# Interleaving query projections with score groups for the single-tile passes, and splitting the start-up loads of activations and norm gains over separate semaphores

A Trainium2 kernel in raw Bass, reviewed for correctness before it was run.

## The reference

~~~python
import jax, jax.numpy as jnp
from jax import lax
import numpy as np
D_MODEL = 1024
BATCH = 1
SEQ = 256
DEPTH = 2
DEC_BATCH = 8
DEC_SEQ = 4
PAST_LEN = 2048
PAGE_SIZE = 128
N_MIXERS = 2
N_A_LAYERS = (DEPTH + 1) // 2
N_B_LAYERS = DEPTH // 2
CHUNK = 128
D_A = 2 * D_MODEL
N_GROUPS_A = 8
D_GROUP_A = D_A // N_GROUPS_A
D_B = D_MODEL
CONV_W = 3
PEER_HEADS = 8
N_KEYS = 128
N_EXPERTS = N_KEYS * N_KEYS
D_QUERY = 256
D_HALF = D_QUERY // 2
TOPK_HALF = 16
TOPK = 16
PEER_BLOCK = 256
EPS = 1e-6
kernel_name = "hybrid_gmlp_shortconv_peer_step"
def rms_norm(x, g):
    xf = x.astype(jnp.float32)
    y = xf * lax.rsqrt(jnp.mean(xf * xf, axis=-1, keepdims=True) + EPS)
    return (y * g.astype(jnp.float32)).astype(x.dtype)
def layer_norm(x, g, b):
    xf = x.astype(jnp.float32)
    mu = jnp.mean(xf, axis=-1, keepdims=True)
    var = jnp.mean(jnp.square(xf - mu), axis=-1, keepdims=True)
    y = (xf - mu) * lax.rsqrt(var + EPS)
    return (y * g.astype(jnp.float32) + b.astype(jnp.float32)).astype(x.dtype)
def chunk_mlp_mixer(x, w_in, ln_g, ln_b, w_s, b_s, w_out):
    bsz, s_len, _ = x.shape
    L = min(s_len, CHUNK)
    C = s_len // L
    z = jax.nn.gelu(x @ w_in)
    u, v = jnp.split(z, 2, axis=-1)
    v = layer_norm(v, ln_g, ln_b)
    mask = jnp.tril(jnp.ones((L, L), dtype=bool))
    ws = jnp.where(mask[None], w_s[:, :L, :L], 0).astype(v.dtype)
    vc = v.reshape(bsz, C, L, N_GROUPS_A, D_GROUP_A)
    bias = jnp.transpose(b_s[:, :L]).astype(v.dtype)
    mixed = jnp.einsum('gij,bcjgd->bcigd', ws, vc) + bias[None, None, :, :, None]
    y = (u * mixed.reshape(bsz, s_len, D_A)) @ w_out
    return y, v
def short_conv_mixer(x, buf, w_in, conv_w, w_out):
    s_len = x.shape[1]
    b_gate, c_gate, h = jnp.split(x @ w_in, 3, axis=-1)
    z = c_gate * h
    zp = jnp.concatenate([buf.astype(z.dtype), z], axis=1)
    conv = sum(conv_w[k] * zp[:, k:k + s_len] for k in range(CONV_W))
    y = (b_gate * conv) @ w_out
    return y, zp[:, s_len:]
def peer_ffn(h, w_query, sub_keys, expert_u, expert_v):
    n_tok = h.shape[0]
    n_blk = -(-n_tok // PEER_BLOCK)
    hp = jnp.pad(h, ((0, n_blk * PEER_BLOCK - n_tok), (0, 0))).reshape(n_blk, PEER_BLOCK, D_MODEL)
    def block(xb):
        q = (xb @ w_query).reshape(PEER_BLOCK, PEER_HEADS, 2, D_HALF)
        s = jnp.einsum('thpd,hpkd->thpk', q.astype(jnp.float32), sub_keys.astype(jnp.float32))
        sv, si = lax.top_k(s, TOPK_HALF)
        cand = sv[:, :, 0, :, None] + sv[:, :, 1, None, :]
        cv, ci = lax.top_k(cand.reshape(PEER_BLOCK, PEER_HEADS, TOPK_HALF * TOPK_HALF), TOPK)
        i1 = jnp.take_along_axis(si[:, :, 0], ci // TOPK_HALF, axis=-1)
        i2 = jnp.take_along_axis(si[:, :, 1], ci % TOPK_HALF, axis=-1)
        idx = i1 * N_KEYS + i2
        g = jax.nn.softmax(cv, axis=-1)
        u_sel = expert_u[idx]
        a = jax.nn.gelu(jnp.einsum('thkd,td->thk', u_sel, xb))
        return jnp.einsum('thk,thkd->td', g.astype(a.dtype) * a, expert_v[idx])
    out = lax.map(block, hp)
    return out.reshape(n_blk * PEER_BLOCK, D_MODEL)[:n_tok]
def setup_inputs(seed: int = 0) -> dict:
    key = jax.random.key(seed)
    ks = jax.random.split(key, 20)
    f32 = jnp.float32
    nrm = lambda k, shape, scale: jax.random.normal(k, shape, f32) * scale
    return {
        "x_prompt": nrm(ks[0], (BATCH, SEQ, D_MODEL), 1.0),
        "x_sample": nrm(ks[1], (DEC_BATCH, DEC_SEQ, D_MODEL), 1.0),
        "state_conv": nrm(ks[2], (N_B_LAYERS, DEC_BATCH, CONV_W - 1, D_B), 0.5),
        "norm_mix": 1.0 + nrm(ks[3], (DEPTH, D_MODEL), 0.02),
        "norm_ffn": 1.0 + nrm(ks[4], (DEPTH, D_MODEL), 0.02),
        "norm_final": 1.0 + nrm(ks[5], (D_MODEL,), 0.02),
        "a_w_in": nrm(ks[6], (N_A_LAYERS, D_MODEL, 2 * D_A), D_MODEL ** -0.5),
        "a_ln_g": 1.0 + nrm(ks[7], (N_A_LAYERS, D_A), 0.02),
        "a_ln_b": nrm(ks[8], (N_A_LAYERS, D_A), 0.02),
        "a_w_s": nrm(ks[9], (N_A_LAYERS, N_GROUPS_A, CHUNK, CHUNK), CHUNK ** -0.5),
        "a_b_s": 1.0 + nrm(ks[10], (N_A_LAYERS, N_GROUPS_A, CHUNK), 0.02),
        "a_w_out": nrm(ks[11], (N_A_LAYERS, D_A, D_MODEL), D_A ** -0.5),
        "b_w_in": nrm(ks[12], (N_B_LAYERS, D_MODEL, 3 * D_B), D_MODEL ** -0.5),
        "b_conv_w": nrm(ks[13], (N_B_LAYERS, CONV_W, D_B), CONV_W ** -0.5),
        "b_w_out": nrm(ks[14], (N_B_LAYERS, D_B, D_MODEL), D_B ** -0.5),
        "peer_w_query": nrm(ks[15], (DEPTH, D_MODEL, PEER_HEADS * D_QUERY), D_MODEL ** -0.5),
        "peer_sub_keys": nrm(ks[16], (DEPTH, PEER_HEADS, 2, N_KEYS, D_HALF), D_HALF ** -0.5),
        "peer_expert_u": nrm(ks[17], (DEPTH, N_EXPERTS, D_MODEL), D_MODEL ** -0.5),
        "peer_expert_v": nrm(ks[18], (DEPTH, N_EXPERTS, D_MODEL), 0.5 * PEER_HEADS ** -0.5),
    }
def reference(x_prompt, x_sample, state_conv, norm_mix, norm_ffn, norm_final,
              a_w_in, a_ln_g, a_ln_b, a_w_s, a_b_s, a_w_out,
              b_w_in, b_conv_w, b_w_out,
              peer_w_query, peer_sub_keys, peer_expert_u, peer_expert_v):
    xp, xs = x_prompt, x_sample
    n_prompt_tok = BATCH * SEQ
    v_rows_sample, conv_prompt, conv_sample = [], [], []
    for i in range(DEPTH):
        j = i // N_MIXERS
        hp = rms_norm(xp, norm_mix[i])
        hs = rms_norm(xs, norm_mix[i])
        if i % N_MIXERS == 0:
            yp, _ = chunk_mlp_mixer(hp, a_w_in[j], a_ln_g[j], a_ln_b[j], a_w_s[j], a_b_s[j], a_w_out[j])
            ys, vs = chunk_mlp_mixer(hs, a_w_in[j], a_ln_g[j], a_ln_b[j], a_w_s[j], a_b_s[j], a_w_out[j])
            v_rows_sample.append(vs)
        else:
            zero_buf = jnp.zeros((BATCH, CONV_W - 1, D_B), hp.dtype)
            yp, bp = short_conv_mixer(hp, zero_buf, b_w_in[j], b_conv_w[j], b_w_out[j])
            ys, bs = short_conv_mixer(hs, state_conv[j], b_w_in[j], b_conv_w[j], b_w_out[j])
            conv_prompt.append(bp)
            conv_sample.append(bs)
        xp = xp + yp
        xs = xs + ys
        tok = jnp.concatenate([rms_norm(xp, norm_ffn[i]).reshape(-1, D_MODEL),
                               rms_norm(xs, norm_ffn[i]).reshape(-1, D_MODEL)], axis=0)
        f = peer_ffn(tok, peer_w_query[i], peer_sub_keys[i], peer_expert_u[i], peer_expert_v[i])
        xp = xp + f[:n_prompt_tok].reshape(xp.shape)
        xs = xs + f[n_prompt_tok:].reshape(xs.shape)
    y_prompt = rms_norm(xp, norm_final)
    y_sample = rms_norm(xs, norm_final)
    return (y_prompt, y_sample, jnp.stack(v_rows_sample), jnp.stack(conv_prompt), jnp.stack(conv_sample))
_drawn_inputs = setup_inputs
def setup_inputs(seed=0):
    import zlib
    import numpy as np
    out = dict(_drawn_inputs(seed))
    spreads = {}
    factors = {'norm_ffn': 3.031, 'norm_final': 7.282, 'a_ln_g': 2.82, 'a_ln_b': 4.316}
    for name, (base, spread) in spreads.items():
        noise = np.random.default_rng([zlib.crc32(name.encode()), seed]).standard_normal(out[name].shape)
        drawn = base * np.exp(spread * noise) if base else spread * noise
        out[name] = __import__('jax').numpy.asarray(drawn.astype(out[name].dtype))
    for name, factor in factors.items():
        out[name] = (out[name] * factor).astype(out[name].dtype)
    return out
~~~

## The kernel before

This version passed the check below.

Parts that the change does not touch are left out, as marked.

~~~python
from contextlib import ExitStack
import numpy as np
import concourse.bass as bass
from concourse import mybir
F32 = mybir.dt.float32
U32 = mybir.dt.uint32
ALU = mybir.AluOpType
ACT = mybir.ActivationFunctionType
AX_X = mybir.AxisListType.X
P = 128
D = 1024
KD = D // P
DA = 2 * D
KA = DA // P
LAYERS = 2
NT = 3
ROWS = [128, 128, 32]
COL = [0, 128, 256]
LCOL = [0, 0, 128]
TOK = 288
PASSES = [(0, (0,)), (0, (1, 2)), (1, (0,)), (1, (1, 2))]
WIDTH = [128, 160, 128, 160]
MAXW = max(WIDTH)
SB, SS = 8, 4
HEADS, NKEYS, TOPK = 8, 128, 16
HP = 2 * HEADS
EXPERTS = NKEYS * NKEYS
GROUPS = 8
EPS = 1e-6
WCOLS = 512
HALF = 8
URING, VRING = 8, 4
FOLD = P // 32
HEADS_OF = [HEADS, HEADS, HEADS // FOLD]
HEAD0 = [0, HEADS_OF[0], HEADS_OF[0] + HEADS_OF[1]]
LAYER_HEADS = sum(HEADS_OF)
NEG = -3.0e38
LAYER_CHUNKS = [
# ... lines 39 to 45 left out
CHUNKS = LAYER_CHUNKS[0] + LAYER_CHUNKS[1]
LAYER_CHUNK0 = [0, len(LAYER_CHUNKS[0])]
PASS_CHUNK0 = [sum(len(LAYER_CHUNKS[l]) for l, _ in PASSES[:n]) for n in range(len(PASSES))]
ROOTS = ([("mix", 0, t) for t in range(NT)] + [("ln", 0, 0), ("ffn", 0, 0), ("ln", 0, 1), ("ln", 0, 2),
         ("ffn", 0, 1), ("ffn", 0, 2), ("mix", 1, 0), ("ffn", 1, 0), ("mix", 1, 1), ("mix", 1, 2),
         ("ffn", 1, 1), ("ffn", 1, 2)] + [("final", 1, t) for t in range(NT)])
NORMS = [("mix", 0, 0), ("mix", 0, 1), ("mix", 0, 2), ("ffn", 0, 0), ("ffn", 0, 1), ("ffn", 0, 2),
         ("mix", 1, 0), ("ffn", 1, 0), ("mix", 1, 1), ("mix", 1, 2), ("ffn", 1, 1), ("ffn", 1, 2)]
def plan_groups():
    order = []
    for n, (l, tiles) in enumerate(PASSES):
        if n == 3:
            order += [("fold", 0, c) for c in range(2)]
        order += [("xT", l, "mix", t, j) for t in tiles for j in range(2)]
        if l == 0:
            order += [("v", c, t) for c in range(4) for t in tiles]
            order += [("u", n, b) for b in range(KA)]
            order += [("mix", n, b) for b in range(KA)]
        else:
            order += [("bch", n, b) for b in range(3 * KD)]
        order += [("out", l, c, t) for c in range(2) for t in tiles]
        order += [("xT", l, "ffn", t, j) for t in tiles for j in range(2)]
        order += [("q", n, b) for b in range(HP)]
        order += [("s", l, t, j) for t in tiles for j in range(4)]
    order += [("fold", 1, c) for c in range(2)]
    groups, ranks, last, turn, banks = {}, {"vector": 0, "scalar": 0, "scores": 0}, {}, 0, 8
    for i, key in enumerate(order):
        if key[0] == "s":
            b, who, banks = (0 if key[2] == 1 else 4) + key[3], "scores", 4
        else:
            b, who = turn % banks, "vector" if key[0] in ("out", "fold") else "scalar"
            turn += 1
        ranks[who] += 1
        groups[key] = (i, b, who, ranks[who], last.get(b))
        last[b] = key
    return groups
def trunk(nc, x_tok, w_chunks, gains, ln_gain, ln_bias, w_s, b_s, conv_w, conv_state, sub_keys,
          expert_u, expert_v, ident_c, iota_c, fold_c, tril_c, smask_c,
          y_tok, v_rows, conv_prompt, conv_sample):
    G = plan_groups()
    with ExitStack() as ctx:
        def sb(name, shape, dt=F32):
            return ctx.enter_context(nc.sbuf_tensor(name, shape, dt))
        def sem(name):
            return ctx.enter_context(nc.semaphore(name))
        x = [sb(f"x{t}", [P, D]) for t in range(NT)]
        xn = [sb(f"xn{t}", [P, D]) for t in range(NT)]
        acc2 = sb("acc2", [P, D])
        xT = sb("xT", [P, KD, TOK])
# ... lines 95 to 97 left out
        arena = sb("arena", [P, KA * MAXW + 2 * DA + 2 * DA])
        qT = sb("qT", [P, HP, MAXW])
        keys = sb("keys", [P, HP, NKEYS])
        gain = sb("gain", [P, 2, D])
        wsm = sb("wsm", [P, GROUPS, P])
        ws2 = sb("ws2", [32, GROUPS, SS])
# ... lines 104 to 115 left out
        csn = sb("csn", [P, KD, SB, 2])
        stats = sb("stats", [P, NT, 4, 6])
        mv = sb("mv", [P, NT, 2])
        root = sb("root", [P, NT])
        rstd = sb("rstd", [P, NT])
        msq = sb("msq", [P, NT])
        idx = sb("idx", [P, NT, HEADS * TOPK], U32)
        gate = sb("gate", [P, NT, HEADS * TOPK])
        idx2 = sb("idx2", [P, HEADS_OF[2] * TOPK], U32)
        gate2 = sb("gate2", [P, HEADS_OF[2] * TOPK])
# ... lines 126 to 130 left out
        work = pick[:, :, :].rearrange("p a b -> p (a b)")
        sh = work[:, 0:4 * NKEYS].rearrange("p (a b) -> p a b", b=NKEYS)
        cand = work[:, 4 * NKEYS:8 * NKEYS].rearrange("p (m a b) -> p m a b", a=TOPK, b=TOPK)
        tv = sb("tv", [P, 4, TOPK])
        ti = sb("ti", [P, 4, TOPK], U32)
# ... lines 136 to 150 left out
        mT = arena[:, o:o + KA * MAXW].rearrange("p (b t) -> p b t", t=MAXW)
        o = KD * MAXW
        cT, hT, bT, gT = (arena[:, m * o:(m + 1) * o].rearrange("p (k t) -> p k t", t=MAXW) for m in range(4))
        bchT = arena[:, 0:3 * o].rearrange("p (b t) -> p b t", t=MAXW)
        o *= 4
        zP = arena[:, o:o + KD * 258].rearrange("p (k t) -> p k t", t=258)
        o += KD * 258
        zS = arena[:, o:o + KD * SB * 6].rearrange("p (k b s) -> p k b s", b=SB, s=6)
        psum = ctx.enter_context(nc.psum_tensor("psum", [P, 8 * 512], F32))
        def bank(key, n=512, rows=P, at=0):
            b = G[key][1]
            return psum[0:rows, b * 512 + at:b * 512 + at + n]
        x_landed, const_landed, ln_landed = sem("x_landed"), sem("const_landed"), sem("ln_landed")
        gain_landed, keys_landed = sem("gain_landed"), sem("keys_landed")
        ws2_landed, ident_landed = sem("ws2_landed"), sem("ident_landed")
        w_landed = [sem(f"w_landed{r}") for r in range(2)]
        w_used = sem("w_used")
        group_done = sem("group_done")
        vector_read, scalar_read = sem("vector_read"), sem("scalar_read")
        scores_copied = sem("scores_copied")
        step = sem("step")
        xn_ready = sem("xn_ready")
        root_asked, root_taken = sem("root_asked"), sem("root_taken")
        v_normed, ws_ready, gated = sem("v_normed"), sem("ws_ready"), sem("gated")
        routed = sem("routed")
        xn2_spread, idx2_ready = sem("xn2_spread"), sem("idx2_ready")
        staged = sem("staged")
        granted, granted_act, granted_dve = sem("granted"), sem("granted_act"), sem("granted_dve")
        u_landed = [sem(f"u_landed{r}") for r in range(URING)]
        v_landed = [sem(f"v_landed{r}") for r in range(VRING)]
        u_used, v_used = sem("u_used"), sem("v_used")
        exp_done, w_ready = sem("exp_done"), sem("w_ready")
        gelu_half_done, gelu_done = sem("gelu_half_done"), sem("gelu_done")
        y_ready, conv_ready = sem("y_ready"), sem("conv_ready")
        v_rows_out, conv_out, y_out = sem("v_rows_out"), sem("conv_out"), sem("y_out")
        N_CONST = 8
        block = ctx.enter_context(nc.Block())
        def route_index(l, t):
            return (l * NT + t) * HEADS
        def head_index(l, t):
            return l * LAYER_HEADS + HEAD0[t]
        def wait_group(e, key):
            e.wait_ge(group_done, G[key][0] + 1)
        @block.sync
        def _(sp):
            sp.dma_start(x[0][:, :], x_tok[0:P, :]).then_inc(x_landed, 16)
            sp.dma_start(gain[:, 0, :], gains[0:1, :].partition_broadcast(P)).then_inc(gain_landed, 16)
            sp.dma_start(ident[:, :], ident_c).then_inc(ident_landed, 16)
            for r in range(2):
                sp.dma_start(wring[:, r, :, :], w_chunks[r]).then_inc(w_landed[r], 16)
            for t in (1, 2):
                sp.dma_start(x[t][0:ROWS[t], :], x_tok[COL[t]:COL[t] + ROWS[t], :]).then_inc(x_landed, 16)
            for n, (l, _) in enumerate(PASSES):
                used, first = PASS_CHUNK0[n], LAYER_CHUNK0[l]
                if n == 2:
                    sp.wait_ge(group_done, G[("s", 0, 2, 3)][0] + 1)
                    sp.dma_start(gain[:, 0, :], gains[2:3, :].partition_broadcast(P)).then_inc(gain_landed, 16)
                    sp.dma_start(gain[:, 1, :], gains[3:4, :].partition_broadcast(P)).then_inc(gain_landed, 16)
                    sp.dma_start(keys[:, :, :], sub_keys[1]).then_inc(keys_landed, 16)
                with sp.Fori(1 if n == 0 else 0, len(LAYER_CHUNKS[l]) // 2) as i:
                    for r in range(2):
                        sp.wait_ge(w_used, used + 2 * i + r - 1)
                        sp.dma_start(wring[:, r, :, :], w_chunks[first + 2 * i + r]).then_inc(w_landed[r], 16)
            sp.wait_ge(group_done, G[("s", 1, 2, 3)][0] + 1)
            sp.dma_start(gain[:, 0, :], gains[4:5, :].partition_broadcast(P)).then_inc(gain_landed, 16)
            for t in range(NT):
                sp.wait_ge(y_ready, t + 1)
                sp.dma_start(y_tok[COL[t]:COL[t] + ROWS[t], :], xn[t][0:ROWS[t], :]).then_inc(y_out, 16)
            sp.wait_ge(y_out, 16 * NT)
        @block.gpsimd
        def _(pool):
            def half(l, t, hf, i, u, vv):
                H, g0 = HEADS_OF[t], head_index(l, t)
                source = idx2[:, :] if t == 2 else idx[:, t, :]
                if u and t < 2 and hf == 0:
                    pool.wait_ge(routed, route_index(l, t) + i + 1)
# ... lines 227 to 233 left out
                if u and not vv:
                    count = 1 + hf
                elif u:
                    count = 4 + (i - 1) * 4 + hf * 2
                else:
                    count = 2 + (H - 1) * 4 + hf + 1
                pool.wait_ge(staged, 4 * g0 + count)
                pool.sem_inc(granted, 1)
                for k in range(HALF):
# ... lines 243 to 260 left out
            for l in range(LAYERS):
                for t in range(NT):
                    if t == 2:
                        pool.wait_ge(idx2_ready, l + 1)
                    H = HEADS_OF[t]
                    for hf in range(2):
                        half(l, t, hf, 0, True, False)
                    for hf in range(2):
                        half(l, t, hf, 1, True, True)
                    if H > 2:
                        with pool.Fori(2, H) as i:
                            for hf in range(2):
                                half(l, t, hf, i, True, True)
                    for hf in range(2):
                        half(l, t, hf, H, False, True)
        @block.tensor
        def _(pe):
            def open_group(key):
                before = G[key][4]
                if before is None:
                    return
                _, _, who, rank, _ = G[before]
                if who == "scores":
                    pe.wait_ge(scores_copied, route_index(before[1], before[2]) + 2 * before[3] + 2)
                else:
                    pe.wait_ge(vector_read if who == "vector" else scalar_read, rank)
            def scalar_has_read(key):
                pe.wait_ge(scalar_read, G[key][3])
            def transposes(l, which, tiles):
                for t in tiles:
                    pe.wait_ge(xn_ready, NORMS.index((which, l, t)) + 1)
                    for j in range(2):
                        key = ("xT", l, which, t, j)
                        open_group(key)
                        r = ROWS[t]
                        for m in range(4):
                            c = (4 * j + m) * P
                            last = nc.tensor.transpose(bank(key, r, at=m * P), xn[t][0:r, c:c + P],
                                                       ident[0:r, 0:r])
                        last.then_inc(group_done, 1)
                scalar_has_read(("xT", l, which, tiles[-1], 1))
            def chunk(n):
                pe.wait_ge(w_landed[n % 2], 16 * (n // 2 + 1))
                return wring[:, n % 2, :, :]
            def chunk_used(key):
                wait_group(pe, key)
                pe.sem_inc(w_used, 1)
            def blocks(n, c0, columns, name, count):
                for c in range(count // 4):
                    w = chunk(c0 + c)
                    for j in range(4):
                        key = (name, n, 4 * c + j)
                        open_group(key)
                        for k in range(KD):
                            last = nc.tensor.matmul(bank(key, WIDTH[n]), w[:, k, j * P:(j + 1) * P],
                                                    xT[:, k, columns], start=(k == 0), stop=(k == KD - 1))
                        last.then_inc(group_done, 1)
                    chunk_used(key)
                return c0 + count // 4
            def out_projection(l, tiles, c0, act, kblocks):
                per = kblocks // KD
                for c in range(2):
                    for h in range(per):
                        w = chunk(c0)
                        c0 += 1
                        for t in tiles:
                            key = ("out", l, c, t)
                            if h == 0:
                                open_group(key)
                            for k in range(KD):
                                kk = h * KD + k
                                mm = nc.tensor.matmul(bank(key, WCOLS, ROWS[t]),
                                                      act[:, kk, LCOL[t]:LCOL[t] + ROWS[t]], w[:, k, :],
                                                      start=(kk == 0), stop=(kk == kblocks - 1))
                            if h == per - 1:
                                mm.then_inc(group_done, 1)
                        if h < per - 1:
                            mm.then_inc(w_used, 1)
                        else:
                            chunk_used(key)
                return c0
            def fold_sums(l):
                pe.wait_ge(v_used, TOPK * (l + 1) * LAYER_HEADS)
                for c in range(2):
                    key = ("fold", l, c)
                    open_group(key)
                    nc.tensor.matmul(bank(key, WCOLS, 32), fold[:, :], acc2[:, c * WCOLS:(c + 1) * WCOLS],
                                     start=True, stop=True).then_inc(group_done, 1)
            pe.wait_ge(ident_landed, 16)
            for n, (l, tiles) in enumerate(PASSES):
                if n == 3:
                    fold_sums(0)
                columns = slice(COL[tiles[0]], COL[tiles[0]] + WIDTH[n])
                c0 = PASS_CHUNK0[n]
                transposes(l, "mix", tiles)
                if l == 0:
                    for c in range(4):
                        w = chunk(c0)
                        c0 += 1
                        for t in tiles:
                            key = ("v", c, t)
                            open_group(key)
                            for k in range(KD):
                                mm = nc.tensor.matmul(bank(key, WCOLS, ROWS[t]),
                                                      xT[:, k, COL[t]:COL[t] + ROWS[t]], w[:, k, :],
                                                      start=(k == 0), stop=(k == KD - 1))
                            mm.then_inc(group_done, 1)
                        chunk_used(key)
                    c0 = blocks(n, c0, columns, "u", KA)
                    pe.wait_ge(ws_ready, 1)
                    pe.wait_ge(const_landed, 16 * N_CONST)
                    pe.wait_ge(v_normed, tiles[-1] + 1)
                    for b in range(KA):
                        key, g = ("mix", n, b), b // 2
                        open_group(key)
                        for t in tiles:
                            r = ROWS[t]
                            out = bank(key, r, at=LCOL[t])
                            m = wsm[:, g, :] if t < 2 else wsm2[:, g, :, :]
                            bias = (brow[0:1, g, :] if t < 2
                                    else brow[0:1, g:g + 1, 0:SS].to_broadcast([1, SB, SS]))
                            nc.tensor.matmul(out, v[t][0:r, b * P:(b + 1) * P], m, start=True, stop=False)
                            mm = nc.tensor.matmul(out, ones[0:1, :], bias, start=False, stop=True)
                        mm.then_inc(group_done, 1)
                    pe.wait_ge(gated, n + 1)
                    c0 = out_projection(l, tiles, c0, uT, KA)
                else:
                    c0 = blocks(n, c0, columns, "bch", 3 * KD)
                    pe.wait_ge(gated, n + 1)
                    c0 = out_projection(l, tiles, c0, gT, KD)
                transposes(l, "ffn", tiles)
                blocks(n, c0, columns, "q", HP)
                pe.wait_ge(keys_landed, 16 * (l + 1))
                scalar_has_read(("q", n, HP - 1))
                for t in tiles:
                    for j in range(4):
                        key = ("s", l, t, j)
                        open_group(key)
                        for m in range(4):
                            hp = 4 * j + m
                            mm = nc.tensor.matmul(bank(key, NKEYS, ROWS[t], at=m * NKEYS),
                                                  qT[:, hp, LCOL[t]:LCOL[t] + ROWS[t]], keys[:, hp, :],
                                                  start=True, stop=True)
                        mm.then_inc(group_done, 1)
            fold_sums(1)
        @block.scalar
        def _(act):
            act.dma_start(gain[:, 1, :], gains[1:2, :].partition_broadcast(P)).then_inc(gain_landed, 16)
            act.dma_start(lng, ln_gain.partition_broadcast(P)).then_inc(ln_landed, 16)
            act.dma_start(lnb, ln_bias.partition_broadcast(P)).then_inc(ln_landed, 16)
            for dst, src in (
                (iota[:, :], iota_c), (fold[:, :], fold_c), (tril[:, :], tril_c), (smask[:, :, :], smask_c),
                (wsm[:, :, :], w_s), (brow[:, :, :], b_s), (convw[:, :, :], conv_w),
                (state[:, :, :, :], conv_state),
            ):
                act.dma_start(dst, src).then_inc(const_landed, 16)
            for b in range(SB):
                act.dma_start(ws2[SS * b:SS * b + SS, :, :], w_s[0:SS, :, 0:SS]).then_inc(ws2_landed, 16)
            act.dma_start(keys[:, :, :], sub_keys[0]).then_inc(keys_landed, 16)
            def read(key, out, func, n=512, rows=P):
                wait_group(act, key)
                nc.scalar.activation(out, bank(key, n, rows), func).then_inc(scalar_read, 1)
            def read_transposes(l, which, tiles):
                for t in tiles:
                    for j in range(2):
                        key = ("xT", l, which, t, j)
                        wait_group(act, key)
                        src = bank(key).rearrange("p (a b) -> p a b", b=P)[:, :, 0:ROWS[t]]
                        nc.scalar.copy(xT[:, 4 * j:4 * j + 4, COL[t]:COL[t] + ROWS[t]], src
                                       ).then_inc(scalar_read, 1)
            def roots(which, l, tiles):
                for t in tiles:
                    act.wait_ge(root_asked, ROOTS.index((which, l, t)) + 1)
                    nc.scalar.activation(root[0:ROWS[t], t:t + 1], root[0:ROWS[t], t:t + 1], ACT.Sqrt
                                         ).then_inc(root_taken, 1)
            def read_v(tiles):
                for c in range(4):
                    for t in tiles:
                        read(("v", c, t), v[t][0:ROWS[t], c * WCOLS:(c + 1) * WCOLS], ACT.Gelu_apprx_tanh,
                             rows=ROWS[t])
            def read_blocks(n, name, out, func, b0, b1):
                for b in range(b0, b1):
# ... lines 443 to 446 left out
            def weigh(l, t, i):
                g = head_index(l, t) + i
                scores = gate2[:, bass.ds(i * TOPK, TOPK)] if t == 2 else gate[:, t, bass.ds(i * TOPK, TOPK)]
                if not (isinstance(g, int) and g == 0):
                    act.wait_ge(w_ready, g)
                    act.sem_inc(granted_act, 1)
                if t == 2:
                    act.wait_ge(idx2_ready, l + 1)
                else:
                    act.wait_ge(routed, route_index(l, t) + i + 1)
                    act.sem_inc(granted_act, 1)
                nc.scalar.activation(eexp[:, :], scores, ACT.Exp, accum_out=esum[:, :]).then_inc(exp_done, 1)
                for h, done in enumerate((gelu_half_done, gelu_done)):
                    act.wait_ge(u_used, TOPK * g + (h + 1) * HALF)
# ... lines 461 to 471 left out
            read_transposes(0, "ffn", (0,))
            read_blocks(0, "q", qT, ACT.Copy, 0, HP)
            act.dma_start(lng, ln_gain.partition_broadcast(P)).then_inc(ln_landed, 16)
            act.dma_start(lnb, ln_bias.partition_broadcast(P)).then_inc(ln_landed, 16)
            read_transposes(0, "mix", (1, 2))
            read_v((1, 2))
# ... lines 478 to 480 left out
            weigh(0, 0, 1)
            act.wait_ge(v_normed, NT)
            act.dma_start(v_rows, v[2][0:32, :]).then_inc(v_rows_out, 16)
            read_blocks(1, "mix", mT, ACT.Copy, 0, KA)
# ... lines 485 to 487 left out
            read_transposes(0, "ffn", (1, 2))
            read_blocks(1, "q", qT, ACT.Copy, 0, HP)
            spread_xn2()
            weigh(0, 0, 4)
# ... lines 492 to 536 left out
        def _(dve):
# ... lines 538 to 563 left out
            def norm_apply(which, l, tiles):
                rstd_of(which, l, tiles)
                for t in tiles:
                    r = ROWS[t]
                    nc.vector.scalar_tensor_tensor(
                        out=xn[t][0:r, :], in0=x[t][0:r, :], scalar=rstd[0:r, t:t + 1],
                        in1=gain[0:r, 1 if which == "ffn" else 0, :], op0=ALU.mult, op1=ALU.mult
                    ).then_inc(y_ready if which == "final" else xn_ready, 1)
            def add_groups(name, l, tiles):
                for c in range(2):
# ... lines 574 to 579 left out
                dve.wait_ge(vector_read, G[key][3])
            def ln_stats(tiles):
                for t in tiles:
                    r = ROWS[t]
# ... lines 584 to 590 left out
            def ln_apply(tiles):
                rstd_of("ln", 0, tiles)
                dve.wait_ge(ln_landed, 32 if tiles == (0,) else 64)
                for t in tiles:
                    r = ROWS[t]
# ... lines 596 to 638 left out
            def route(l, t, i):
                R = ROWS[t]
                V = nc.vector
# ... lines 642 to 644 left out
                def copy_scores():
                    b0 = G[("s", l, t, 0)][1] * 512
                    V.tensor_copy(sh[0:R, :, :].rearrange("p a b -> p (a b)"),
                                  psum[0:R, bass.ds(b0 + i * 2 * NKEYS, 4 * NKEYS)]).then_inc(scores_copied, 2)
                    dve.drain()
                def first8(lists):
# ... lines 651 to 690 left out
                def finish():
                    V.tensor_reduce(picked[0:R, :, :, :].rearrange("p a b c -> p (a b c)"), pick[0:R, :, :],
                                    AX_X, ALU.add)
                    dve.drain()
                    V.scalar_tensor_tensor(out=eidx[0:R, :, :], in0=picked[0:R, :, 0, :], scalar=float(NKEYS),
                                           in1=picked[0:R, :, 1, :], op0=ALU.mult, op1=ALU.add)
                    dve.drain()
                    V.tensor_scalar(idx[0:R, t, bass.ds(i * TOPK, 2 * TOPK)],
                                    eidx[0:R, :, :].rearrange("p a b -> p (a b)"), float(l * EXPERTS), None,
                                    ALU.add).then_inc(routed, 2)
                return [copy_scores, lambda: first8(sides), lambda: next8(sides), candidates,
                        lambda: first8(both), lambda: next8(both), positions, compare, choose, finish]
            def gather_head(l, t, i, u, vv, beside=None):
                g = head_index(l, t) + i
                into = acc2 if t == 2 else x[t]
                def reduce_u(k):
                    dve.wait_ge(u_landed[k % URING], 16 * (TOPK // URING * g + k // URING + 1))
# ... lines 708 to 729 left out
                for k in range(TOPK):
# ... lines 731 to 737 left out
                    for f in (beside or {}).get(k, ()):
                        f()
            def heads(l, t, first, stop, routes=None, extra=None, each=1):
                def beside(i):
                    at = {k: list(f) for k, f in (extra or {}).items()}
                    if routes:
                        for n, f in enumerate(route(*routes(i))):
                            at.setdefault(2 + n + n // 3, []).append(f)
                    return at
                if stop - first == 1:
                    gather_head(l, t, first, True, first > 0, beside(first))
                elif each == 1:
                    with dve.Fori(first, stop) as i:
                        gather_head(l, t, i, True, True, beside(i))
                else:
                    with dve.Fori(first // each, stop // each) as j:
                        for m in range(each):
                            i = j * each + m
                            gather_head(l, t, i, True, True, beside(i) if m == each - 1 else None)
            def scores_ready(l, t):
                wait_group(dve, ("s", l, t, 3))
            dve.wait_ge(x_landed, 16 * NT)
            dve.wait_ge(gain_landed, 32)
            norm_stats((0,))
            norm_apply("mix", 0, (0,))
            norm_stats((1, 2))
            norm_apply("mix", 0, (1, 2))
            did(nc.vector.memset(zeros[:, :], 0.0))
            did(nc.vector.memset(ones[:, :], 1.0))
            did(nc.vector.memset(acc2[:, :], 0.0))
            did(nc.vector.memset(wsm2[:, :, :, :], 0.0))
            dve.wait_ge(const_landed, 16 * N_CONST)
            dve.wait_ge(ws2_landed, 16 * SB)
            after(steps[0])
            for g in range(GROUPS):
                nc.vector.copy_predicated(wsm[:, g, :], tril[:, :], zeros[:, :])
                nc.vector.copy_predicated(wsm2[:, g, :, :], smask[:, :, :],
                                          ws2[:, g:g + 1, :].to_broadcast([32, SB, SS]))
            dve.drain().then_inc(ws_ready, 1)
            ln_stats((0,))
            ln_apply((0,))
            dve.wait_ge(scalar_read, G[("u", 0, KA - 1)][3])
            spatial_gate(0)
            add_groups("out", 0, (0,))
            norm_stats((0,))
            norm_apply("ffn", 0, (0,))
            scores_ready(0, 0)
            for f in route(0, 0, 0):
                f()
            dve.drain()
            dve.wait_ge(xn_ready, NORMS.index(("ffn", 0, 0)) + 1)
            heads(0, 0, 0, 1, lambda i: (0, 0, 2), {15: [lambda: ln_stats((1, 2))]})
            heads(0, 0, 1, 2, lambda i: (0, 0, 4), {0: [lambda: ln_apply((1, 2))]})
            heads(0, 0, 2, 3, lambda i: (0, 0, 6), {6: [lambda: spatial_gate(1)]})
            heads(0, 0, 3, 4, None,
                  {15: [lambda: add_groups("out", 0, (1, 2)), lambda: norm_stats((1, 2))]})
            heads(0, 0, 4, 5, None, {0: [lambda: norm_apply("ffn", 0, (1, 2))]})
            scores_ready(0, 1)
            heads(0, 0, 5, HEADS, lambda i: (0, 1, 2 * i - 10))
            gather_head(0, 0, HEADS, False, True)
            dve.wait_ge(v_used, TOPK * head_index(0, 1))
            dve.wait_ge(gain_landed, 64)
            heads(0, 1, 0, 1, lambda i: (0, 1, 6), {0: [lambda: norm_stats((0,))]})
            scores_ready(0, 2)
            heads(0, 1, 1, 2, lambda i: (0, 2, 0), {0: [lambda: norm_apply("mix", 1, (0,))]})
            heads(0, 1, 2, 3, lambda i: (0, 2, 2),
                  {0: [lambda: short_conv(2, 0)],
                   15: [lambda: add_groups("out", 1, (0,)), lambda: norm_stats((0,))]})
            heads(0, 1, 3, 4, lambda i: (0, 2, 4), {0: [lambda: norm_apply("ffn", 1, (0,))]})
            heads(0, 1, 4, 5, lambda i: (0, 2, 6))
            scores_ready(1, 0)
            heads(0, 1, 5, HEADS, lambda i: (1, 0, 2 * i - 10))
            def spread_samples(l):
                n = HEADS_OF[2] * TOPK
# ... lines 812 to 816 left out
            spread_samples(0)
            gather_head(0, 1, HEADS, False, True)
            dve.wait_ge(xn2_spread, FOLD - 1)
            heads(0, 2, 0, 1, lambda i: (1, 0, 6))
            heads(0, 2, 1, 2)
            gather_head(0, 2, HEADS_OF[2], False, True)
            dve.wait_ge(xn_ready, NORMS.index(("ffn", 1, 0)) + 1)
            heads(1, 0, 0, 1, None,
                  {1: [lambda: add_groups("fold", 0, (2,)), lambda: norm_stats((1, 2)),
                       lambda: did(nc.vector.memset(acc2[:, :], 0.0))]})
            heads(1, 0, 1, 2, None, {0: [lambda: norm_apply("mix", 1, (1, 2))]})
            heads(1, 0, 2, 3, None, {8: [lambda: short_conv(3, 1)]})
            heads(1, 0, 3, 4, None, {15: [lambda: add_groups("out", 1, (1, 2)), lambda: norm_stats((1, 2))]})
            heads(1, 0, 4, 5, None, {0: [lambda: norm_apply("ffn", 1, (1, 2))]})
            scores_ready(1, 1)
            heads(1, 0, 5, HEADS, lambda i: (1, 1, 2 * i - 10))
            gather_head(1, 0, HEADS, False, True)
            dve.wait_ge(v_used, TOPK * head_index(1, 1))
            dve.wait_ge(gain_landed, 80)
            heads(1, 1, 0, 1, lambda i: (1, 1, 6), {0: [lambda: norm_stats((0,))]})
            scores_ready(1, 2)
            heads(1, 1, 1, 2, lambda i: (1, 2, 0), {0: [lambda: norm_apply("final", 1, (0,))]})
            heads(1, 1, 2, HEADS, lambda i: (1, 2, i - 1), each=2)
            spread_samples(1)
            gather_head(1, 1, HEADS, False, True)
            dve.wait_ge(v_used, TOPK * head_index(1, 2))
            dve.wait_ge(xn2_spread, 2 * (FOLD - 1))
            heads(1, 2, 0, 1, None, {0: [lambda: norm_stats((1,))]})
            heads(1, 2, 1, 2, None, {0: [lambda: norm_apply("final", 1, (1,))]})
            gather_head(1, 2, HEADS_OF[2], False, True)
            add_groups("fold", 1, (2,))
            norm_stats((2,))
            norm_apply("final", 1, (2,))
_OUTS = {"y_tok": (TOK, D), "v_rows": (32, DA), "conv_prompt": (P, KD, 2), "conv_sample": (P, KD, SB, 2)}
def kernel(x_prompt, x_sample, state_conv, norm_mix, norm_ffn, norm_final,
# ... lines 852 to 859 left out
    a = {
        "x_tok": np.concatenate([np.asarray(x_prompt).reshape(-1, D), np.asarray(x_sample).reshape(-1, D)]),
        "w_chunks": np.stack([np.asarray(matrices[m])[r:r + D, c:c + WCOLS].reshape(KD, P, WCOLS).transpose(1, 0, 2)
                              for m, c, r in CHUNKS]),
        "gains": np.stack([np.asarray(g) for g in
                           (norm_mix[0], norm_ffn[0], norm_mix[1], norm_ffn[1], norm_final)]),
        "ln_gain": np.asarray(a_ln_g),
# ... lines 867 to 870 left out
        "conv_state": np.asarray(state_conv)[0].reshape(SB, 2, KD, P).transpose(3, 2, 0, 1),
        "sub_keys": np.asarray(peer_sub_keys).reshape(LAYERS, HP, NKEYS, P).transpose(0, 3, 1, 2),
        "expert_u": np.asarray(peer_expert_u).reshape(LAYERS * EXPERTS, D),
        "expert_v": np.asarray(peer_expert_v).reshape(LAYERS * EXPERTS, D),
        "ident_c": np.eye(P, dtype=np.float32),
        "iota_c": np.tile(np.arange(TOPK, dtype=np.float32), (P, 1)),
# ... lines 877 to 883 left out
    for name, arr in a.items():
        arrays[name + "_dram"] = arr = np.ascontiguousarray(arr)
        aps[name] = nc.dram_tensor(name + "_dram", arr.shape, mybir.dt.from_np(arr.dtype), kind="ExternalInput").ap()
    for name, shape in _OUTS.items():
        aps[name] = nc.dram_tensor(name + "_dram", shape, F32, kind="ExternalOutput").ap()
# ... lines 889 to 896 left out
~~~

## The change

In a pass with one token tile, the tensor engine now computes four query blocks and then immediately their score group, so top-k routing can begin after the first quarter of the scores. The query blocks use PSUM banks 0-3 from the start, which leaves banks 4-7 to the scores. At start-up, the first tile's normalisation waits only for its own rows and the mix gain. The ffn gain gets its own semaphore and is loaded late, and the scalar queue holds its loads back until the first tile has landed.

~~~diff
--- before.py
+++ after.py
@@ -64,15 +64,21 @@
         else:
             order += [("bch", n, b) for b in range(3 * KD)]
         order += [("out", l, c, t) for c in range(2) for t in tiles]
         order += [("xT", l, "ffn", t, j) for t in tiles for j in range(2)]
-        order += [("q", n, b) for b in range(HP)]
-        order += [("s", l, t, j) for t in tiles for j in range(4)]
+        if len(tiles) == 1:
+            for j in range(4):
+                order += [("q", n, 4 * j + b) for b in range(4)] + [("s", l, tiles[0], j)]
+        else:
+            order += [("q", n, b) for b in range(HP)]
+            order += [("s", l, t, j) for t in tiles for j in range(4)]
     order += [("fold", 1, c) for c in range(2)]
     groups, ranks, last, turn, banks = {}, {"vector": 0, "scalar": 0, "scores": 0}, {}, 0, 8
     for i, key in enumerate(order):
+        if key[0] == "q":
+            banks = 4
         if key[0] == "s":
-            b, who, banks = (0 if key[2] == 1 else 4) + key[3], "scores", 4
+            b, who = (0 if key[2] == 1 else 4) + key[3], "scores"
         else:
             b, who = turn % banks, "vector" if key[0] in ("out", "fold") else "scalar"
             turn += 1
         ranks[who] += 1
@@ -159,9 +165,10 @@
         psum = ctx.enter_context(nc.psum_tensor("psum", [P, 8 * 512], F32))
         def bank(key, n=512, rows=P, at=0):
             b = G[key][1]
             return psum[0:rows, b * 512 + at:b * 512 + at + n]
-        x_landed, const_landed, ln_landed = sem("x_landed"), sem("const_landed"), sem("ln_landed")
+        x0_landed, x_landed = sem("x0_landed"), sem("x_landed")
+        const_landed, ln_landed, ffn_gain_landed = sem("const_landed"), sem("ln_landed"), sem("ffn_gain_landed")
         gain_landed, keys_landed = sem("gain_landed"), sem("keys_landed")
         ws2_landed, ident_landed = sem("ws2_landed"), sem("ident_landed")
         w_landed = [sem(f"w_landed{r}") for r in range(2)]
         w_used = sem("w_used")
@@ -192,9 +199,9 @@
         def wait_group(e, key):
             e.wait_ge(group_done, G[key][0] + 1)
         @block.sync
         def _(sp):
-            sp.dma_start(x[0][:, :], x_tok[0:P, :]).then_inc(x_landed, 16)
+            sp.dma_start(x[0][:, :], x_tok[0:P, :]).then_inc(x0_landed, 16)
             sp.dma_start(gain[:, 0, :], gains[0:1, :].partition_broadcast(P)).then_inc(gain_landed, 16)
             sp.dma_start(ident[:, :], ident_c).then_inc(ident_landed, 16)
             for r in range(2):
                 sp.dma_start(wring[:, r, :, :], w_chunks[r]).then_inc(w_landed[r], 16)
@@ -204,9 +211,9 @@
                 used, first = PASS_CHUNK0[n], LAYER_CHUNK0[l]
                 if n == 2:
                     sp.wait_ge(group_done, G[("s", 0, 2, 3)][0] + 1)
                     sp.dma_start(gain[:, 0, :], gains[2:3, :].partition_broadcast(P)).then_inc(gain_landed, 16)
-                    sp.dma_start(gain[:, 1, :], gains[3:4, :].partition_broadcast(P)).then_inc(gain_landed, 16)
+                    sp.dma_start(gain[:, 1, :], gains[3:4, :].partition_broadcast(P)).then_inc(ffn_gain_landed, 16)
                     sp.dma_start(keys[:, :, :], sub_keys[1]).then_inc(keys_landed, 16)
                 with sp.Fori(1 if n == 0 else 0, len(LAYER_CHUNKS[l]) // 2) as i:
                     for r in range(2):
                         sp.wait_ge(w_used, used + 2 * i + r - 1)
@@ -304,11 +311,11 @@
                 return wring[:, n % 2, :, :]
             def chunk_used(key):
                 wait_group(pe, key)
                 pe.sem_inc(w_used, 1)
-            def blocks(n, c0, columns, name, count):
-                for c in range(count // 4):
-                    w = chunk(c0 + c)
+            def blocks(n, c0, columns, name, count, first=0):
+                for c in range(first // 4, (first + count) // 4):
+                    w = chunk(c0 + c - first // 4)
                     for j in range(4):
                         key = (name, n, 4 * c + j)
                         open_group(key)
                         for k in range(KD):
@@ -338,8 +345,18 @@
                             mm.then_inc(w_used, 1)
                         else:
                             chunk_used(key)
                 return c0
+            def scores(n, l, t, j):
+                scalar_has_read(("q", n, 4 * j + 3))
+                key = ("s", l, t, j)
+                open_group(key)
+                for m in range(4):
+                    hp = 4 * j + m
+                    mm = nc.tensor.matmul(bank(key, NKEYS, ROWS[t], at=m * NKEYS),
+                                          qT[:, hp, LCOL[t]:LCOL[t] + ROWS[t]], keys[:, hp, :],
+                                          start=True, stop=True)
+                mm.then_inc(group_done, 1)
             def fold_sums(l):
                 pe.wait_ge(v_used, TOPK * (l + 1) * LAYER_HEADS)
                 for c in range(2):
                     key = ("fold", l, c)
@@ -388,25 +405,22 @@
                     c0 = blocks(n, c0, columns, "bch", 3 * KD)
                     pe.wait_ge(gated, n + 1)
                     c0 = out_projection(l, tiles, c0, gT, KD)
                 transposes(l, "ffn", tiles)
-                blocks(n, c0, columns, "q", HP)
                 pe.wait_ge(keys_landed, 16 * (l + 1))
-                scalar_has_read(("q", n, HP - 1))
-                for t in tiles:
+                if len(tiles) == 1:
                     for j in range(4):
-                        key = ("s", l, t, j)
-                        open_group(key)
-                        for m in range(4):
-                            hp = 4 * j + m
-                            mm = nc.tensor.matmul(bank(key, NKEYS, ROWS[t], at=m * NKEYS),
-                                                  qT[:, hp, LCOL[t]:LCOL[t] + ROWS[t]], keys[:, hp, :],
-                                                  start=True, stop=True)
-                        mm.then_inc(group_done, 1)
+                        c0 = blocks(n, c0, columns, "q", 4, 4 * j)
+                        scores(n, l, tiles[0], j)
+                else:
+                    blocks(n, c0, columns, "q", HP)
+                    for t in tiles:
+                        for j in range(4):
+                            scores(n, l, t, j)
             fold_sums(1)
         @block.scalar
         def _(act):
-            act.dma_start(gain[:, 1, :], gains[1:2, :].partition_broadcast(P)).then_inc(gain_landed, 16)
+            act.wait_ge(x0_landed, 16)
             act.dma_start(lng, ln_gain.partition_broadcast(P)).then_inc(ln_landed, 16)
             act.dma_start(lnb, ln_bias.partition_broadcast(P)).then_inc(ln_landed, 16)
             for dst, src in (
                 (iota[:, :], iota_c), (fold[:, :], fold_c), (tril[:, :], tril_c), (smask[:, :, :], smask_c),
@@ -415,8 +429,9 @@
             ):
                 act.dma_start(dst, src).then_inc(const_landed, 16)
             for b in range(SB):
                 act.dma_start(ws2[SS * b:SS * b + SS, :, :], w_s[0:SS, :, 0:SS]).then_inc(ws2_landed, 16)
+            act.dma_start(gain[:, 1, :], gains[1:2, :].partition_broadcast(P)).then_inc(ffn_gain_landed, 16)
             act.dma_start(keys[:, :, :], sub_keys[0]).then_inc(keys_landed, 16)
             def read(key, out, func, n=512, rows=P):
                 wait_group(act, key)
                 nc.scalar.activation(out, bank(key, n, rows), func).then_inc(scalar_read, 1)
@@ -753,14 +768,15 @@
                     with dve.Fori(first // each, stop // each) as j:
                         for m in range(each):
                             i = j * each + m
                             gather_head(l, t, i, True, True, beside(i) if m == each - 1 else None)
-            def scores_ready(l, t):
-                wait_group(dve, ("s", l, t, 3))
-            dve.wait_ge(x_landed, 16 * NT)
-            dve.wait_ge(gain_landed, 32)
+            def scores_ready(l, t, j=3):
+                wait_group(dve, ("s", l, t, j))
+            dve.wait_ge(x0_landed, 16)
             norm_stats((0,))
+            dve.wait_ge(gain_landed, 16)
             norm_apply("mix", 0, (0,))
+            dve.wait_ge(x_landed, 16 * (NT - 1))
             norm_stats((1, 2))
             norm_apply("mix", 0, (1, 2))
             did(nc.vector.memset(zeros[:, :], 0.0))
             did(nc.vector.memset(ones[:, :], 1.0))
@@ -779,15 +795,17 @@
             dve.wait_ge(scalar_read, G[("u", 0, KA - 1)][3])
             spatial_gate(0)
             add_groups("out", 0, (0,))
             norm_stats((0,))
+            dve.wait_ge(ffn_gain_landed, 16)
             norm_apply("ffn", 0, (0,))
-            scores_ready(0, 0)
+            scores_ready(0, 0, 0)
             for f in route(0, 0, 0):
                 f()
             dve.drain()
             dve.wait_ge(xn_ready, NORMS.index(("ffn", 0, 0)) + 1)
-            heads(0, 0, 0, 1, lambda i: (0, 0, 2), {15: [lambda: ln_stats((1, 2))]})
+            heads(0, 0, 0, 1, lambda i: (0, 0, 2), {1: [lambda: scores_ready(0, 0, 1)], 15: [lambda: ln_stats((1, 2))]})
+            scores_ready(0, 0)
             heads(0, 0, 1, 2, lambda i: (0, 0, 4), {0: [lambda: ln_apply((1, 2))]})
             heads(0, 0, 2, 3, lambda i: (0, 0, 6), {6: [lambda: spatial_gate(1)]})
             heads(0, 0, 3, 4, None,
                   {15: [lambda: add_groups("out", 0, (1, 2)), lambda: norm_stats((1, 2))]})
@@ -795,9 +813,10 @@
             scores_ready(0, 1)
             heads(0, 0, 5, HEADS, lambda i: (0, 1, 2 * i - 10))
             gather_head(0, 0, HEADS, False, True)
             dve.wait_ge(v_used, TOPK * head_index(0, 1))
-            dve.wait_ge(gain_landed, 64)
+            dve.wait_ge(gain_landed, 32)
+            dve.wait_ge(ffn_gain_landed, 32)
             heads(0, 1, 0, 1, lambda i: (0, 1, 6), {0: [lambda: norm_stats((0,))]})
             scores_ready(0, 2)
             heads(0, 1, 1, 2, lambda i: (0, 2, 0), {0: [lambda: norm_apply("mix", 1, (0,))]})
             heads(0, 1, 2, 3, lambda i: (0, 2, 2),
@@ -831,9 +850,9 @@
             scores_ready(1, 1)
             heads(1, 0, 5, HEADS, lambda i: (1, 1, 2 * i - 10))
             gather_head(1, 0, HEADS, False, True)
             dve.wait_ge(v_used, TOPK * head_index(1, 1))
-            dve.wait_ge(gain_landed, 80)
+            dve.wait_ge(gain_landed, 48)
             heads(1, 1, 0, 1, lambda i: (1, 1, 6), {0: [lambda: norm_stats((0,))]})
             scores_ready(1, 2)
             heads(1, 1, 1, 2, lambda i: (1, 2, 0), {0: [lambda: norm_apply("final", 1, (0,))]})
             heads(1, 1, 2, HEADS, lambda i: (1, 2, i - 1), each=2)
~~~

## The check

The check is the build for the chip, then a run in the instruction-level simulator with its race detector on. The run must end, and the outputs must be finite and agree with the reference within bounds. The ways it can end:

A. it passes
B. a data race: two accesses to the same memory (SBUF, PSUM or DRAM) that nothing orders, a PSUM bank conflict among them
C. a semaphore race: a wait that different increments can meet, or an increment or clear that is not ordered with a wait and can change what the wait sees
D. deadlock or hang: instructions wait on each other for ever, whether the build finds the cycle, the simulator stops, or the run times out
E. NaN or inf turns up in an output or on the way
F. wrong values: finite, but they differ from the reference by more than the check allows
G. a read of memory that was never written or still holds another tile's data, or an access out of bounds
H. the build refuses the kernel: no space, an operand or instruction that the hardware rules do not allow, or a check of the builder such as low-precision accumulation
I. the chip stops the program with an error

## The review, before the run

**Group numbering.** `plan_groups` emits `q[4j..4j+3]`, then `s[j]`, for one-tile passes. PE runs `blocks(n, c0, columns, "q", 4, 4 * j)` and then `scores(n, l, tiles[0], j)`, which is the same order, so `group_done` counts still match. Scores have their own rank counter and scalar still meets the q groups in order, so `scalar_read` ranks are unchanged.

**Weight ring.** With `first=4j`, the loop runs once with c=j. `chunk(c0 + c - first // 4)` is `chunk(c0)`, and the return value is c0+1. Each chunk still gives one `w_used`, so SP's wait of m-1 for chunk m holds.

**PSUM banks, pass 0.**
- Turns before q are xT 0-1, v 2-5, u 6-21, mix 22-37, out 38-39 and xT 40-41.
- q takes turns 42-57 modulo 4. Its first previous owners are mix at turns 34 and 35 and xT at turns 40 and 41, all read by scalar.
- Scores take banks 4-7. Their previous owners are mix at turns 36-37 and out at 38-39. `open_group` waits for the matching scalar or vector rank, and those reads are already behind.
- Later passes already used four banks, and the turn count is unchanged.

**qT.** `scalar_has_read(("q", n, 4 * j + 3))` covers exactly the blocks `scores` reads. Scalar may be writing the next four blocks, which are disjoint. Pass 1 rewrites qT only after a q group that PE issues after all pass 0 scores.

**Earlier routing on DVE.** Route head 0 reads bank 4 after `scores_ready(0, 0, 0)`. Route head 2 copies bank 5 at k=2, and the wait on score group 1 sits at k=1. Routes 4 and 6 follow `scores_ready(0, 0)`. Each route copies one whole bank and adds 2 to `scores_copied`, matching `route_index + 2*j + 2`.

**Deadlock, pass 2.** This place deserves the least trust.
- `s(1,0,j)` reuses the bank of `s(0,2,j)`, and PE now waits for that copy in the middle of the q blocks.
- The copies for j=0..3 come in heads 1, 2, 3 and 4 of tile 1, each at k=2. The ffn norm that releases these q blocks is at k=0 of head 3.
- Copies 0 and 1 are therefore past. q12-15 wait for copy 2 at k=2 of head 3. Copy 3 in head 4 holds only s3, after every q block.
- A cycle would need DVE, before k=2 of head 3, to wait on scalar work placed after the q reads. Head 3 needs the weights of head 2. That scalar code is left out, but the visible pass 1 pattern reads q and then runs `weigh(0, 0, 4)`, the head in which the norm runs, so the previous weigh should precede the reads. A q read split by `weigh(0,1,3)` would also be safe, since it waits for nothing later than head 3's u work.

**Keys.** The `keys_landed` wait moves ahead of q. Layer 1 keys are issued after `s(0,2,3)` and before pass 2's weight loads, so nothing circular arises. All layer 0 key readers are finished by then.

**Load semaphores.**
- `x0_landed` gets 16. `x_landed` gets 32 from tiles 1 and 2, against a wait of `16 * (NT - 1)` = 32.
- `gain_landed` receives three DMAs, with waits of 16, 32 and 48. `ffn_gain_landed` receives two, with waits of 16 and 32.
- SP's second load on each is issued after `s(0,2,3)`, which follows DVE's first wait through the norms and PE. The third gain load follows `s(1,2,3)` likewise. No later increment can satisfy an earlier wait, and no gain row is overwritten before its last reader.
- `dve.wait_ge(ffn_gain_landed, 16)` precedes the first use of `gain[:, 1]`. Scalar issues that load after waiting only for `x0_landed`, which SP feeds unconditionally.

**Shapes and numerics.** The same matmuls run with the same start and stop flags, and the four score matmuls per bank use disjoint columns. Two more semaphores fit, and SBUF is unchanged.

Chances: A 0.90, B 0.03, C 0.02, D 0.03, E 0.002, F 0.008, G 0.004, H 0.004, I 0.002.

Forecast: A

## The result

The version passed the check.

## Which parts matter

Each of these was run through the same check:

- the change without its part at lines 392 to 419 (from `blocks(n, c0, columns, "q", HP)`) of the kernel before: failed with a semaphore race ("SemaphoreRace: DVE (I-6270) waits for semaphore $105 gain_landed >= 16, which can be met by Activation (I-5429) (incremented it to 16) and also by SP (I-53) (incremented it to 32): on hardware the wait may pass after either.")

## Why

**Gain semaphores: decided by a run.** DVE's first gain wait drops from 32 to 16: `dve.wait_ge(gain_landed, 16)`. That is sound only if the first increment of `gain_landed` can come from one load.

- In the full change, SP's load of `gain[:, 0, :]` is that load. The ffn row goes to `ffn_gain_landed`.
- The run without the part at lines 392 to 419 kept scalar's old load of `gain[:, 1, :]` with `.then_inc(gain_landed, 16)`. The tool reported that `gain_landed >= 16` "can be met by Activation (I-5429) (incremented it to 16) and also by SP (I-53) (incremented it to 32)".
- DVE could then have normalised with a mix gain that had not landed. The old wait for 32 was sound with both loads on one semaphore, because it counted all of them.

The later loads do not reopen the problem. SP issues the second load on each semaphore after `G[("s", 0, 2, 3)]` is done, which lies downstream of DVE's first waits. The third load on `gain_landed` follows `s(1,2,3)`. DVE waits for 16, 32 and 48 on one semaphore, and for 16 and 32 on the other.

**The ffn row.** The early wait no longer covers row 1. `dve.wait_ge(ffn_gain_landed, 16)` stands directly before `norm_apply("ffn", 0, (0,))`. Without it the read would be unordered with the DMA (not run).

**qT.** In a one-tile pass, each score group reads four blocks that scalar has just written. Scalar can write the next four only once their q groups are done, and PE issues those after the score group. `scalar_has_read(("q", n, 4 * j + 3))` covers the four blocks that `scores` reads. Dropping that wait would let PE read blocks scalar had not finished (not run).

**Plan and issue order.** `wait_group` uses a position in `order`, so PE must issue groups in that order. `plan_groups` and the PE loop both place `s[j]` after `q[4j..4j+3]`. `chunk(c0 + c - first // 4)` cancels the offset in c, since c0 already advances by one per call. Without the subtraction, j=1 would skip a weight chunk (not run).

**Score banks.** In pass 0, q uses turns 42 to 57 modulo 4, so banks 0-3. Scores use banks 4-7. DVE's copy of bank 4 therefore does not share a bank with the q matmuls. `open_group` looks up the true previous owner. That order alone is not enough: had all of pass 0's q blocks kept eight banks, q block 12 (turn 54, bank 6) would have waited for the copy of `s(0,0,2)`, which DVE makes only after `scores_ready(0, 0)`, and that waits for a group behind q block 12 (not run).

**Early routing.** The route of head 2 copies its bank at k=2. `scores_ready(0, 0, 1)` runs at k=1. `scores_ready(0, 0)` precedes routes 4 and 6.

**Pass 2.** In code order on DVE, the copies of `s(0,2,0)`, `s(0,2,1)`, `s(0,2,2)` and `s(0,2,3)` stand at k=2 of heads 1 to 4 of tile 1. The ffn norm stands at k=0 of head 3. When PE reaches these q blocks, the first two copies are past. `s(1,0,2)` waits for the copy in head 3, so the last four q blocks wait behind it. `s(1,0,3)` waits for the copy in head 4, after all q blocks. The full run ended, so no cycle closes.

**Not settled.** The run with a part left out also restored the old PE order against the new plan. It stopped first on the semaphore race and therefore says nothing about that order. Scalar's pass 2 sequence is not printed, so its place in the argument rests on the full run.

## On a chip

No run on a chip is shown, so neither timing nor any gain from starting the routing earlier is established. The Trainium skill's page "DMA: Bandwidth & Descriptors" says that increments from DMAs in flight together on one semaphore can fill a count before the earlier one has fully landed. By the code, the changed load waits either count every load issued so far or have a later load ordered behind them.

## The review in hindsight

The forecast was right. The step that decided it was the count of the load semaphores: "No later increment can satisfy an earlier wait", backed by which DMA feeds which semaphore and what holds SP's later loads back. The run with a part left out failed at exactly this point, once scalar's load stayed on `gain_landed` while the wait was 16.

The review gave its least trust to the pass 2 bank reuse. It worked out heads and k positions correctly, and inferred the order of the left-out scalar lines from the visible pass 1 pattern. The passing run agrees with that.

Its remark that scalar may be writing the next four qT blocks during a score group does not fit the issue order, since PE issues their q groups after that score group. The conclusion about qT is not affected.

One small gap: it did not say that the lowered wait and the move of scalar's load are a pair. That pairing is the coupling the run exposed. The old code shows it too: one load from SP and one from scalar fed the same semaphore, and only a wait for their total was safe.

## What to carry to other kernels

When a wait on a shared load semaphore is lowered so that work can start earlier, list every increment that could count towards the new value, on every queue. If two unordered loads could supply it, in whole or in part, and the wait is for less than their total, the wait names neither, and the load that is not wanted can be given its own semaphore or be issued only after the wait has passed. Change the wait and the increments together: here the lowered wait with one old increment left in place failed as a semaphore race.
